# A change to a kernel

A Trainium2 kernel in raw Bass. Each change is traced through the code before it is run; then its result is given, and at the end why.

## The inputs

From the reference program:

~~~python
D_MODEL = 1024
BATCH = 1
SEQ = 256
DEPTH = 2
GRID_W = 64
CTX_LEN = 256
N_MOD = 6
HEAD_DIM = 64
N_DIR = 2
RMS_EPS = 1e-6
DN_HEADS = (3 * D_MODEL) // (8 * HEAD_DIM)
DN_HEAD_DIM = HEAD_DIM
DN_WIDTH = DN_HEADS * DN_HEAD_DIM
DN_CONV = 3
DN_CHUNK = 64
SW_Q_HEADS = (3 * D_MODEL) // (8 * HEAD_DIM)
SW_KV_HEADS = SW_Q_HEADS // 3
SW_HEAD_DIM = HEAD_DIM
SW_WIDTH = SW_Q_HEADS * SW_HEAD_DIM
SW_KV_WIDTH = SW_KV_HEADS * SW_HEAD_DIM
SW_WINDOW = 128
SW_BLOCK = 128
ROPE_THETA = 10000.0
NEG_INF = -1e30
HY_CH = D_MODEL - DN_WIDTH - SW_WIDTH
HY_ORDER = 2
HY_CONV = 3
HY_BANDS = 16
HY_EMB = 1 + 2 * HY_BANDS
HY_FFN = 64
HY_FAST_DECAY = 0.3
HY_SLOW_DECAY = 1.5
HY_TARGET = 1e-2
IN_SIZES = (3 * DN_WIDTH, DN_WIDTH, N_DIR * DN_HEADS, N_DIR * DN_HEADS, (HY_ORDER + 1) * HY_CH, SW_WIDTH, SW_KV_WIDTH, SW_KV_WIDTH)
N_IN = sum(IN_SIZES)
DENSE_FF = 256 * ((8 * D_MODEL // 3 + 255) // 256)
N_EXPERTS = 8
TOP_K = 2
EXPERT_FF = 7 * D_MODEL // 2
N_MOE = DEPTH // 2
~~~

The reference program's inputs, by name, type and shape:

~~~text
x: float32 [1, 256, 1024]
c: float32 [1, 1024]
ctx: float32 [1, 256, 1024]
c_ctx: float32 [1024]
w_mod: float32 [2, 1024, 6144]
b_mod: float32 [2, 6144]
norm_mix_g: float32 [2, 1024]
norm_ffn_g: float32 [2, 1024]
w_in: float32 [2, 1024, 2968]
dn_conv_w: float32 [2, 3, 1152]
dn_a_log: float32 [2, 2, 6]
dn_dt_bias: float32 [2, 2, 6]
dn_norm_g: float32 [2, 64]
hy_conv_w: float32 [2, 3, 768]
hy_w1: float32 [2, 33, 64]
hy_b1: float32 [2, 64]
hy_freq1: float32 [2, 64]
hy_w2: float32 [2, 64, 64]
hy_b2: float32 [2, 64]
hy_freq2: float32 [2, 64]
hy_w3: float32 [2, 64, 1024]
hy_b3: float32 [2, 1024]
hy_skip: float32 [2, 2, 256]
sw_sink: float32 [2, 6]
w_out: float32 [2, 1024, 1024]
ffn_w_gate: float32 [1, 1024, 2816]
ffn_w_up: float32 [1, 1024, 2816]
ffn_w_down: float32 [1, 2816, 1024]
moe_router: float32 [1, 1024, 8]
moe_w_gate: float32 [1, 8, 1024, 3584]
moe_w_up: float32 [1, 8, 1024, 3584]
moe_w_down: float32 [1, 8, 3584, 1024]
final_norm_g: float32 [1024]
~~~

## The kernel

This version passes the check below. Parts that the changes do not touch are left out, as marked.

~~~python
from contextlib import ExitStack
import numpy as np
import concourse.bass as bass
from concourse import mybir
P = 128
ALU = mybir.AluOpType
ACT = mybir.ActivationFunctionType
F32 = mybir.dt.float32
U32 = mybir.dt.uint32
X_AXIS = mybir.AxisListType.X
D_MODEL = 1024
SEQ = 256
N_TOK = 2 * SEQ
N_LAYERS = 2
HEAD = 64
DN_HEADS = 6
# ... lines 17 to 33 left out
PROBS = DIRS * DN_HEADS
# ... lines 35 to 37 left out
CHUNK = P
LEVELS = 7
# ... lines 40 to 52 left out
QUAD = 32
NARROW = 64
MOE_F = 4 * P
MOE_ROUNDS = FFN_EXPERT // MOE_F
(K_ID, K_ONE, K_BLK, K_INC, K_LVL, K_COS, K_SIN, K_ROT, K_BAND, K_IOTA, K_SUM, K_END) = np.cumsum(
    [0, P, P, P, 2 * P, 2 * LEVELS * P, SEQ, SEQ, P, 2 * N_TOK, P, 2]).tolist()
# ... lines 59 to 62 left out
def shape_constants():
# ... lines 64 to 70 left out
    for lv in range(LEVELS):
        b = 1 << lv
        same = (t[:, None] // (2 * b)) == (t[None] // (2 * b))
        fwd = same & (t[:, None] // b % 2 == 0) & (t[None] // b % 2 == 1)
        k[:, K_LVL + lv * P:K_LVL + (lv + 1) * P] = fwd
        k[:, K_LVL + (LEVELS + lv) * P:K_LVL + (LEVELS + lv + 1) * P] = fwd.T
# ... lines 77 to 108 left out
    both = np.stack([win, win], axis=1)
    both[0, 1] = 0.0
    h[:, H_WIN:H_WIN + 4 * HY_CH] = both.reshape(2, P, 2 * HY_CH).transpose(1, 0, 2).reshape(P, -1)
    return k, h
def build(nc, a, out):
    with ExitStack() as ctx:
# ... lines 115 to 118 left out
        ps = [ctx.enter_context(nc.psum_tensor(f"bank{i}", [P, 512], F32)) for i in range(8)]
# ... lines 120 to 147 left out
        hy, at = carve(0, HY_TILES, N_TOK)
        qT, at = carve(at, SW_TILES, N_TOK)
        kT, after_proj = carve(at, N_TOK)
        hc, at = carve(after_proj, H_END)
        w3, at = carve(at, 4 * HY_CH)
        w12, at = carve(at, P)
        kre, at = carve(at, 2, 2 * HY_CH)
        kim, at = carve(at, 2, 2 * HY_CH)
        hy_scratch = at
        kern, at = carve(at, 2, 2, 2 * HY_CH)
        hh1, at = carve(at, SEQ)
        hh2, at = carve(at, SEQ)
        htmp, at = carve(at, SEQ)
        htmp2, at = carve(at, SEQ)
        hnorm, at = carve(at, 2 * HY_CH)
        hskip, at = carve(at, 2 * HY_CH)
# ... lines 164 to 167 left out
        ut, at = carve(hy_scratch, 2, N_TOK)
        x1t, at = carve(at, 2, N_TOK)
        pre, at = carve(at, 2, N_TOK)
        pim, at = carve(at, 2, N_TOK)
        ptmp, at = carve(at, N_TOK)
        SC_BUFS, SC_BANKS = 3, (0, 1, 6)
        sc, at = carve(after_proj, SC_BUFS, N_TOK)
        pT, at = carve(at, 2, N_TOK)
        rot, at = carve(at, 4, SEQ)
        st, at = carve(at, SC_BUFS, 8)
        sqb, at = carve(at, 2, N_TOK)
        unit, at = carve(at, 2, N_TOK)
        ktok, at = carve(0, TT, DN_HEADS * HEAD)
        vtok, at = carve(at, TT, DN_HEADS * HEAD)
        gt, at = carve(at, TT, PROBS)
        bt, at = carve(at, TT, PROBS)
        gc, at = carve(at, TT, PROBS)
        eg, at = carve(at, TT, PROBS)
        gtmp, at = carve(at, TT, PROBS)
        gtmp2, at = carve(at, TT, PROBS)
        kds, at = carve(at, PROBS)
        Amat, at = carve(at, PROBS, CHUNK)
        Xm, at = carve(at, PROBS, CHUNK)
        XT, at = carve(at, PROBS, CHUNK)
        Bm, at = carve(at, PROBS, CHUNK)
        QK, at = carve(at, PROBS, CHUNK)
        egb, at = carve(at, 2 * PAIRS, CHUNK)
        kb, at = carve(at, 2 * PAIRS, CHUNK)
        state, at = carve(at, 2 * PAIRS, P)
        kd, at = carve(at, 2 * PAIRS, P)
        rhs, at = carve(at, PROBS, HEAD)
        Am, at = carve(at, PROBS, CHUNK)
        qd, at = carve(at, 2 * PAIRS, CHUNK)
        vnew = kb.rearrange("p a b -> p (a b)").rearrange("p (q d) -> p q d", q=PROBS)
        sil, at = carve(0, 2, N_TOK)
        act, at = carve(at, 2, 2, N_TOK)
        htok, at = carve(0, 2, D_MODEL)
        sel, at = carve(at, 2, PASSES + 1, P)
        selT, at = carve(at, PASSES + 1, SEQ)
        xg, at = carve(at, KT, P)
        msil, at = carve(at, MOE_F)
        matok, at = carve(at, MOE_F)
        aT, at = carve(at, 2, 4, P)
        ytok, at = carve(at, D_MODEL)
        selnow, at = carve(at, SEQ)
        gplace, at = carve(at, PASSES + 1)
        gpass, at = carve(at, 1)
        lg, at = carve(at, 2, 8)
        top, at = carve(at, 2, 8)
        tix, at = carve(at, 2, 8)
        tmp8, at = carve(at, 2, 8)
        mx, at = carve(at, 2, PASSES + 1)
        gx, at = carve(at, 2, PASSES + 1)
        rx, at = carve(at, 2, PASSES + 1)
        over8, at = carve(at, 8)
        incl8, at = carve(at, 8)
        hot8, at = carve(at, 8)
        prod8, at = carve(at, 2, 8)
        metaf, at = carve(at, 1 + EXTRA + PASSES)
        rxn, at = carve(at, 2, PASSES)
        wr, at = carve(at, KT, N_EXPERTS)
        meta = sb("meta", [P, 1 + EXTRA + PASSES], mybir.dt.int32)
        topi = sb("topi", [P, 2, 8], U32)
        rms_r, at = carve(0, N_TOK)
        rms_s, at = carve(at, N_TOK)
# ... lines 233 to 236 left out
        def XT_flat(i):
            return Xm.rearrange("p a b -> p (a b)")[:, i * N_TOK:(i + 1) * N_TOK] if i < 3 else \
                XT.rearrange("p a b -> p (a b)")[:, (i - 3) * N_TOK:(i - 2) * N_TOK]
# ... lines 240 to 287 left out
        am_ready, b_ready, b_copied = sem("am_ready"), sem("b_ready"), sem("b_copied")
        p_ready, x_done = sem("p_ready"), sem("x_done")
        r_ready, diff_ready = sem("r_ready"), sem("diff_ready")
        egb_ready, decay_ready = sem("egb_ready"), sem("decay_ready")
        kds_ready, kd_ready = sem("kds_ready"), sem("kd_ready")
# ... lines 293 to 344 left out
        def out_slot_loads(layer, j, s):
            cols = slice(j * 2 * P, (j + 1) * 2 * P)
# ... lines 347 to 446 left out
                    e = sp.value_load(meta[0:1, bass.ds(p + 1, 1)], min_val=0, max_val=N_EXPERTS - 1)
                    moe_pass(p + N_EXPERTS, e)
            sp.wait_ge(rows_out, 2)
            sp.dma_start(out[0].rearrange("(t p) n -> p t n", p=P),
                         hT[:, 0:4, :].rearrange("p (t k) n -> p t (k n)", t=2)).then_inc(out_done, 16)
            sp.wait_ge(out_done, 16)
        class Link:
            def __init__(self, eng, chain):
                self.eng, self.chain, self.n, self.phases, self.told = eng, chain, 0, 0, {}
            def __call__(self, ins):
                self.n += 1
                ins.then_inc(self.chain, 1)
                self.eng.wait_ge(self.chain, self.n)
            def later(self, ins):
                self.n += 1
                ins.then_inc(self.chain, 1)
                return self.n
            def end_phase(self):
                self.phases += 1
                self.eng.drain().then_inc(phase, 1)
                self.eng.wait_ge(phase, 4 * self.phases)
        STEP_TILES = [(0, 1), (1, 0), (2, 3), (3, 2)]
        GROUPS = [(g, g // 2, slice(3 * g, 3 * g + 3)) for g in range(4)]
        def col(q):
            return q // DN_HEADS * DN_HEADS + q % PAIRS * 2 + q // PAIRS % 2
        def cols3(g):
            return slice(col(3 * g), col(3 * g) + 2 * PAIRS - 1, 2)
        ended = []
        def three(b):
            return ps[b][:, 0:3 * P].rearrange("p (a b) -> p a b", a=3)
        def six(b):
            return ps[b][:, 0:DN_HEADS * HEAD].rearrange("p (a b) -> p a b", a=DN_HEADS)
        def seg(ap, lo):
            return ap[:, lo:N_TOK].rearrange("p (s t) -> p s t", t=SEQ)
        def mask(col, n=3):
            return con[:, col:col + P].unsqueeze(1).to_broadcast([P, n, P])
        def over(ap, n):
            return ap.unsqueeze(2).to_broadcast([P, ap.shape[1], n])
        def jobs(layer):
            lat = [(1, i, h, t) for i in range(SW_TILES) for h in range(2) for t in range(2)]
            return lat if layer == N_LAYERS - 1 else lat + [(0,) + j[1:] for j in lat]
        SIL0, A0, ADD0 = 2 * DENSE_ROUNDS, 2 * DENSE_ROUNDS, KT * DENSE_ROUNDS
        PRIME = 2
        ATT_BASE = [0, len(jobs(0))]
        def read_before(n):
            kinds = ["abv"] * 2 + [k for k, _ in in_tiles]
            mine = ("z", "q", "k")
# ... lines 494 to 499 stand in the diff
        def _(pe):
            link = Link(pe, None)
            T = nc.tensor
            s = 0
            def full(s):
                pe.wait_ge(slot_full[s % RING], landed[s])
            def rms(lo, m):
                for i in range(KT):
                    k = i // 2 + i % 2 * 4
                    pe.wait_ge(sq_dve if i % 2 else sq_act, 4 * m + i // 2 + 1)
                    last = T.matmul(ps[0][:, lo:N_TOK], ones, hT[:, k, lo:N_TOK], start=(i == 0), stop=(i == KT - 1))
                last.then_inc(sum_sq, 1)
            def modulated(m, k):
                if k in POOL_TILES:
                    pe.wait_ge(h_pool, len(POOL_TILES) * m + POOL_TILES.index(k) + 1)
                else:
                    pe.wait_ge(h_act, len(ACT_TILES) * m + ACT_TILES.index(k) + 1)
            pe.wait_ge(setup_in, 16 * 6)
            tok = hT[:, :, :].rearrange("p (t k) n -> p t (k n)", t=TT)
            for k in range(KT):
                for t in range(TT):
                    T.transpose(ps[k][:, t * P:(t + 1) * P], tok[:, t, k * P:(k + 1) * P], ident)
            link.end_phase()
            link.end_phase()
            T.transpose(ps[0][:, 0:3 * KT], vrow2[0:3 * KT, :], ident[0:3 * KT, 0:3 * KT])
            link.end_phase()
            link.end_phase()
            def fourier(dst, tab, src, lo=0):
                for f in range(2):
                    for t in range(2):
                        T.matmul(ps[dst + f][:, lo:N_TOK], hc[:, tab + t * SEQ + f * P:tab + t * SEQ + (f + 1) * P],
                                 src(t), start=(t == 0), stop=(t == 1))
            def filter_stage(layer, n):
                if n == 0:
                    pe.wait_ge(rows_in, ROW_LOADS * 16 * (layer + 1))
                    T.transpose(ps[1][:, 0:V_END], vrow[0:V_END, :], ident[0:V_END, 0:V_END])
                elif n == 2:
                    T.matmul(ps[0][0:HEAD, 0:SEQ], w12[0:33, 0:HEAD], hc[0:33, H_FEAT:H_FEAT + SEQ], start=True, stop=True)
                elif n == 5:
                    T.matmul(ps[0][0:HEAD, 0:SEQ], w12[0:HEAD, HEAD:P], hh1[0:HEAD, :], start=True, stop=True)
                elif n == 8:
                    for mt in range(2):
                        for d in range(2):
                            T.matmul(ps[2 * mt + d][:, :], hh2[0:HEAD + 1, mt * P:(mt + 1) * P],
                                     w3[0:HEAD + 1, d * 2 * HY_CH:(d + 1) * 2 * HY_CH], start=True, stop=True)
                elif n == 11:
                    for m, sq in enumerate([kre[:, 0], kre[:, 1], kim[:, 0], kim[:, 1]]):
# ... lines 547 to 551 left out
            def hyena(layer, lo):
                for tt in range(2):
                    for st_ in range(lo // SEQ, 2):
                        for i in range(2):
                            tok0 = st_ * SEQ + tt * P
                            at = slice(st_ * SEQ + i * P, st_ * SEQ + (i + 1) * P)
# ... lines 558 to 583 left out
            def attention(layer):
# ... lines 585 to 591 left out
                def scores(n):
                    lat, i, half, qt = todo[n]
                    rows_ = slice(half * HEAD, (half + 1) * HEAD)
# ... lines 595 to 608 left out
                def values(n):
                    lat, i, half, qt = todo[n]
                    rows_ = slice(half * HEAD, (half + 1) * HEAD)
# ... lines 612 to 637 left out
            def delta(layer, lo):
# ... lines 639 to 656 left out
                for i in range(4):
                    want_o = not (layer == N_LAYERS - 1 and i < 2)
                    G0, D0 = (layer * 4 + i) * 4, (layer * 4 + i) * DIRS
                    def rows_of(g, n):
                        h = col(3 * g + n) % DN_HEADS
                        tile = STEP_TILES[i][g // 2]
                        return slice(h % 2 * HEAD, (h % 2 + 1) * HEAD), h // 2, slice(tile * P, (tile + 1) * P)
                    for g, d, qs in GROUPS:
# ... lines 665 to 671 left out
                    for d in range(DIRS):
                        tile = STEP_TILES[i][d]
                        for j in range(PAIRS):
                            for half in range(2):
                                q = d * DN_HEADS + 2 * j + half
                                r_ = slice(half * HEAD, (half + 1) * HEAD)
                                last = T.matmul(ps[4 + d][r_, j * P:(j + 1) * P], bt[:, tile, q:q + 1].to_broadcast([P, HEAD]),
                                                ident, start=True, stop=True)
                        last.then_inc(beta_ready, 1)
                    def kq(g):
                        for n in range(3):
                            r_, j, c_ = rows_of(g, n)
                            last = T.matmul(ps[6 + g % 2][:, n * P:(n + 1) * P], qkv[r_, PAIRS + j, c_], qkv[r_, j, c_],
                                            start=True, stop=True)
                        last.then_inc(kq_ready, 1)
                    def kk(g):
                        for n in range(3):
                            r_, j, c_ = rows_of(g, n)
                            last = T.matmul(ps[4 + g % 2][:, n * P:(n + 1) * P], qkv[r_, PAIRS + j, c_],
                                            kb[r_, g // 2 * PAIRS + j, :], start=True, stop=True)
                        last.then_inc(kk_ready, 1)
                    kq(0)
                    kq(1)
                    pe.wait_ge(kb_ready, D0 + 2)
                    kk(0)
                    kk(1)
                    for g in (2, 3):
                        pe.wait_ge(qk_read, G0 + g - 1)
                        kq(g)
                    for g in (2, 3):
                        pe.wait_ge(a_ready, G0 + g - 1)
                        kk(g)
                    for d in range(DIRS):
                        pe.wait_ge(qk_read, G0 + d + 3)
                        cols = slice(STEP_TILES[i][d] * P, (STEP_TILES[i][d] + 1) * P)
                        for j in range(PAIRS):
                            last = T.matmul(ps[6 + d][:, j * P:(j + 1) * P], qkv[:, PAIRS + j, cols],
                                            state[:, d * PAIRS + j, :], start=True, stop=True)
                        last.then_inc(ks_ready, 1)
                    for g, d, qs in GROUPS:
                        pe.wait_ge(x0_ready, G0 + g + 1)
                        for n, q in enumerate(range(3 * g, 3 * g + 3)):
                            last = T.transpose(ps[g][:, n * P:(n + 1) * P], XT[:, q, :], ident)
                        last.then_inc(xt_turned, 1)
                    for lv in range(1, LEVELS):
                        for g, d, qs in GROUPS:
                            ix = lvl_index(layer, i, lv, g)
                            pe.wait_ge(am_ready, ix + 1)
                            if lv > 1:
                                pe.wait_ge(x_done, ix - 3)
# ... lines 722 to 729 stand in the diff
                            pe.wait_ge(b_copied, ix + 1)
                            if g >= 2:
                                pe.wait_ge(x_done, ix - 1)
                            elif lv == 1:
# ... lines 734 to 743 stand in the diff
                        for q in range(d * DN_HEADS, (d + 1) * DN_HEADS):
                            h = col(q) % DN_HEADS
                            last = T.matmul(ps[2 + d][:, h * HEAD:(h + 1) * HEAD], XT[:, q, :], rhs[:, col(q), :],
                                            start=True, stop=True)
                        last.then_inc(v_ready, 1)
                    for d in range(DIRS):
                        pe.wait_ge(vnew_ready, D0 + d + 1)
                        pe.wait_ge(kd_ready, D0 + d + 1)
                        if want_o:
                            pe.wait_ge(qd_ready, D0 + d + 1)
                            pe.wait_ge(qk_ready, G0 + 2 * d + 2)
                        for j in range(PAIRS):
                            if want_o:
                                T.matmul(ps[4 + d][:, j * P:(j + 1) * P], state[:, d * PAIRS + j, :],
                                         qd[:, d * PAIRS + j, :], start=True, stop=False, skip_group_check=True)
                                for half in range(2):
                                    q = d * DN_HEADS + half * PAIRS + j
                                    T.matmul(ps[4 + d][half * HEAD:(half + 1) * HEAD, j * P:(j + 1) * P],
                                             vnew[:, col(q), :], QK[:, q, :], start=False, stop=True, skip_group_check=True)
                            q = d * DN_HEADS + 2 * j
                            last = T.matmul(ps[6 + d][:, j * P:(j + 1) * P], kd[:, d * PAIRS + j, :],
                                            vnew[:, q:q + 2, :].rearrange("p a b -> p (a b)"), start=True, stop=True)
                        last.then_inc(out_ready, 1)
                link.end_phase()
                link.end_phase()
                for j in range(PAIRS):
                    T.matmul(ps[j][:, lo:N_TOK], blk, XT_flat(j)[:, lo:N_TOK], start=True, stop=True)
                link.end_phase()
                link.end_phase()
                link.end_phase()
            def gate_up(R, ft, sg, lo, first):
                if not first:
                    pe.wait_ge(act_ready, 2 * R + ft - 1)
                for which in range(2):
                    for k in range(KT):
                        if first and ft == which == 0:
                            modulated(1, k)
                        last = T.matmul(ps[2 * ft + which][:, lo:N_TOK], wide(sg + which)[:, k, ft * P:(ft + 1) * P],
                                        hT[:, k, lo:N_TOK], start=(k == 0), stop=(k == KT - 1))
                last.then_inc(gu_ready, 1)
            def down(R, par, sd, lo, first):
                pe.wait_ge(act_ready, 2 * R + 2)
                for d in range(KT):
                    if not (first and d < 4):
                        pe.wait_ge(down_added, KT * R + d - 3)
                    for ft in range(2):
                        last = T.matmul(ps[4 + d % 4][:, lo:N_TOK], deep(sd)[:, ft, d * P:(d + 1) * P],
                                        act[:, par, ft, lo:N_TOK], start=(ft == 0), stop=(ft == 1))
                    last.then_inc(down_ready, 1)
            for layer in range(N_LAYERS):
                last_layer = layer == N_LAYERS - 1
                lo = SEQ if last_layer else 0
                for j in range(MOD_SLOTS):
# ... lines 797 to 800 left out
                    for k in range(KT):
                        r_ = slice(k % 4 * QUAD, (k % 4 + 1) * QUAD)
                        last = T.matmul(ps[5 + b % 3][r_, j % 2 * 2 * P:(j % 2 + 1) * 2 * P], cs[:, k, :],
# ... lines 804 to 872 left out
                else:
# ... lines 874 to 913 left out
                    def expert(pi, narrow):
# ... lines 915 to 917 left out
                        def project(bank, j):
                            for h in range(2):
                                full_moe(j + h)
                                for k in range(4):
                                    for ct in range(2 if narrow else 1):
                                        r_ = slice(ct * NARROW, (ct + 1) * NARROW) if narrow else slice(0, P)
                                        c_ = slice(ct * 2 * P, (ct + 1) * 2 * P) if narrow else slice(0, MOE_F)
                                        last = T.matmul(ps[bank][r_, 0:c_.stop - c_.start], xg[:, 4 * h + k, r_],
                                                        half_k(S_MOE + j + h)[:, k, c_],
# ... lines 927 to 936 left out
                        def down(r, j):
# ... lines 938 to 940 left out
                            for h in range(2):
                                full_moe(j + h)
                                for f in range(2):
                                    for half in range(2):
                                        r_ = slice(half * NARROW, (half + 1) * NARROW) if narrow else slice(0, P)
                                        last = T.matmul(ps[4 + half][r_, :], aT[:, r % 2, 2 * h + f, 0:r_.stop - r_.start],
# ... lines 947 to 973 left out
                        for d in range(KT):
                            r_ = slice(d // 4 * NARROW, (d // 4 + 1) * NARROW) if narrow else slice(0, P)
                            last = T.matmul(ps[d // 2][:, d % 2 * SEQ:(d % 2 + 1) * SEQ], ytok[r_, d * P:(d + 1) * P],
                                            selnow[r_, :], start=True,
# ... lines 978 to 1002 left out
        def _(ac):
# ... lines 1004 to 1012 left out
            def modulated(which, lo, base):
                for k in ACT_TILES:
                    ac.wait_ge(normed, base + k + 1)
                    for st_ in range(lo // SEQ, 2):
                        cols = slice(st_ * SEQ, (st_ + 1) * SEQ)
# ... lines 1018 to 1022 left out
            for k in range(4, KT):
                link(A.copy(xT[:, k, :], ps[k][:, :]))
            link.end_phase()
            link.end_phase()
            link(A.copy(vcol2[:, :], ps[0][:, 0:3 * KT]))
# ... lines 1028 to 1039 left out
            def hyena(lo):
                link.end_phase()
                for t in range(2):
                    link(A.copy(ut[:, t, lo:N_TOK], ps[t][:, lo:N_TOK]))
# ... lines 1044 to 1046 left out
            def attention(layer):
# ... lines 1048 to 1060 left out
                def copies(n):
# ... lines 1062 to 1065 left out
                    A.copy(pT[:, n % 2, 0:nk * P], ps[2 + n % 2][:, 0:nk * P]).then_inc(turn_read, 1)
# ... lines 1067 to 1072 left out
                    A.activation(unit[:, i % 2, :], ps[7][:, :], ACT.Ln, bias=eps_col).then_inc(ln_ready, 1)
                    ac.wait_ge(ln_ready, m + 1)
                    A.activation(unit[:, i % 2, :], unit[:, i % 2, :], ACT.Exp, scale=-0.5).then_inc(unit_ready, 1)
                for it in range(len(todo) + 1):
                    if it < len(todo):
                        exps(it)
                    if it:
                        copies(it - 1)
                    if it % 2 == 1 and it // 2 < 2 * PAIRS:
                        units(it // 2)
                link.end_phase()
            def delta(layer, lo):
                link(A.activation(bt[:, :, :], abv[:, :, 12:24], ACT.Sigmoid))
                link.end_phase()
                link.end_phase()
                link(A.activation(gtmp[:, :, :], gtmp[:, :, :], ACT.Exp, scale=-1.0))
                link(A.activation(gtmp2[:, :, :], gtmp[:, :, :], ACT.Ln, bias=one_col))
                link(A.activation(rows[:, 0:12], rows[:, 0:12], ACT.Exp))
                link.end_phase()
                link.end_phase()
                link.end_phase()
                for t in range(TT):
                    link(A.copy(ktok[:, t, :], ps[2 * t][:, 0:3 * P]))
                link.end_phase()
                link.end_phase()
                link(A.copy(gc[:, :, :].rearrange("p a b -> p (a b)"), ps[0][:, 0:TT * PROBS]))
                link(A.activation(eg[:, :, :], gc[:, :, :], ACT.Exp))
                link.end_phase()
                for i in range(4):
                    G0, D0 = (layer * 4 + i) * 4, (layer * 4 + i) * DIRS
                    if i:
                        ac.wait_ge(state_ready, D0)
                    for g, d, qs in GROUPS:
                        r_ = slice(g % 2 * HEAD, (g % 2 + 1) * HEAD)
                        ac.wait_ge(r_ready, G0 + g + 1)
                        A.activation(egb[r_, d * PAIRS:(d + 1) * PAIRS, :], three(g)[r_, :, :],
                                     ACT.Exp).then_inc(egb_ready, 1)
                    for g, d, qs in GROUPS:
                        ac.wait_ge(diff_ready, G0 + g + 1)
                        A.activation(Amat[:, qs, :], Amat[:, qs, :], ACT.Exp).then_inc(decay_ready, 1)
                    A.activation(kds[:, :], kds[:, :], ACT.Exp).then_inc(kds_ready, 1)
                    for g, d, qs in GROUPS:
                        ac.wait_ge(xt_turned, G0 + g + 1)
                        A.copy(Xm[:, qs, :], three(g)).then_inc(xm_ready, 1)
                    for lv in range(1, LEVELS):
                        for g, d, qs in GROUPS:
                            ix = lvl_index(layer, i, lv, g)
# ... lines 1120 to 1126 stand in the diff
                        A.copy(vnew[:, d * DN_HEADS:(d + 1) * DN_HEADS, :], six(2 + d)).then_inc(vnew_ready, 1)
                link.end_phase()
                for j in range(PAIRS):
                    link(A.activation(XT_flat(j)[:, lo:N_TOK], hT[:, j, lo:N_TOK], ACT.Square))
                link.end_phase()
                link.end_phase()
                for j in range(PAIRS):
                    link(A.activation(XT_flat(j)[:, lo:N_TOK], ps[j][:, lo:N_TOK], ACT.Ln, scale=1.0 / HEAD,
                                      bias=eps_col))
                for j in range(PAIRS):
                    link(A.activation(XT_flat(j)[:, lo:N_TOK], XT_flat(j)[:, lo:N_TOK], ACT.Exp, scale=-0.5))
                link.end_phase()
                link.end_phase()
            def silus(R, ft, lo, first):
                ac.wait_ge(gu_ready, 2 * R + ft + 1)
                if not first:
                    ac.wait_ge(act_ready, 2 * R + ft - 1)
                A.activation(sil[:, ft, lo:N_TOK], ps[2 * ft][:, lo:N_TOK], ACT.Silu).then_inc(sil_ready, 1)
            n_normed = 0
            for layer in range(N_LAYERS):
                last_layer = layer == N_LAYERS - 1
                lo = SEQ if last_layer else 0
                for j in range(MOD_SLOTS):
                    b = j // 2
                    if j % 2:
                        ac.wait_ge(mod_ready, layer * MOD_SLOTS + j + 1)
                        A.copy(modr(b), ps[5 + b % 3][:, :]).then_inc(mod_copied, 1)
                    if 0 <= j - FILTER_FIRST < FILTER_STAGES:
                        filter_stage(j - FILTER_FIRST)
                link.end_phase()
                link.end_phase()
                rms(0, 2 * layer)
                modulated(0, 0, n_normed)
                n_normed += KT
                kinds = ["abv"] * 2 + [k for k, _ in in_tiles]
                for n in range(2, len(kinds)):
                    kind, i = in_tiles[n - 2]
                    if kind == "hy":
                        continue
                    if kind == "dn":
                        who, per, upto = read_before(n)
                        ac.wait_ge(who, layer * per + upto)
                        link(A.activation(qkv[:, i, :], qkv[:, i, :], ACT.Silu))
                        continue
                    ac.wait_ge(proj_ready, layer * len(kinds) + n + 1)
                    _, per, upto = read_before(n)
                    if kind == "z":
                        A.activation(zz[:, i, lo:N_TOK], ps[n % 4][:, lo:N_TOK], ACT.Silu).then_inc(copy_done, 1)
                    elif kind == "q":
                        A.copy(qT[:, i, lo:N_TOK], ps[n % 4][:, lo:N_TOK]).then_inc(copy_done, 1)
                    else:
                        A.copy(kT[:, :], ps[n % 4][:, :]).then_inc(copy_done, 1)
# ... lines 1179 to 1192 left out
                else:
                    link.end_phase()
                    for n in range(4):
                        link(A.copy(htok[:, n // 2, n % 2 * 512:(n % 2 + 1) * 512], ps[1 + n][:, :]))
# ... lines 1197 to 1203 left out
                    for b in range(6):
                        w = min(2, PASSES - 2 * b)
                        last = A.copy(selT[:, 2 * b:2 * b + w, :], ps[b][:, 0:w * SEQ].rearrange("p (a b) -> p a b", a=w))
# ... lines 1207 to 1214 left out
                    def fetch(pi):
                        A.copy(xg[:, 0:4, :], ps[6][:, :].rearrange("p (a b) -> p a b", a=4))
                        A.copy(xg[:, 4:8, :], ps[7][:, :].rearrange("p (a b) -> p a b", a=4)).then_inc(xg_ready, 1)
                    def copy_turn(pi, r, narrow):
# ... lines 1219 to 1223 left out
                        if narrow:
                            A.copy(aT[:, r % 2, :, 0:NARROW].rearrange("p (a f) n -> p f a n", f=2),
                                   ps[3][:, 0:2 * P].rearrange("p (f a n) -> p f a n", f=2, a=2)).then_inc(aT_ready, 1)
                        else:
                            A.copy(aT[:, r % 2, :, :],
                                   ps[3][:, :].rearrange("p (a b) -> p a b", a=4)).then_inc(aT_ready, 1)
                    def expert(pi, narrow):
# ... lines 1231 to 1240 left out
                        A.copy(selnow[:, :], selT[:, bass.ds(pi, 1), :].rearrange("p a b -> p (a b)"))
                        ac.wait_ge(slot_used, (pi + 1) * len(MOE_ORDER))
                        for half in range(2):
                            r_ = slice(half * NARROW, (half + 1) * NARROW) if narrow else slice(0, P)
                            A.copy(ytok[r_, half * 512:(half + 1) * 512], ps[4 + half][r_, :]).then_inc(y_copied, 1)
# ... lines 1246 to 1271 left out
            for k in range(4):
                for t in range(2):
                    link(A.copy(hT[:, 2 * t + k // 4, k % 4 * P:(k % 4 + 1) * P], ps[k][:, t * P:(t + 1) * P]))
# ... lines 1275 to 1277 left out
        def _(ve):
# ... lines 1279 to 1307 left out
            def filter_stage(n):
# ... lines 1309 to 1328 left out
                elif n == 12:
                    for mt in range(2):
                        tt(kre[:, mt], kern[:, mt, 0, :], kern[:, mt, 1, :], ALU.add)
                        tt(kern[:, mt, 1, :], kern[:, mt, 1, :], kern[:, mt, 0, :], ALU.subtract)
# ... lines 1333 to 1340 left out
            def hyena(lo):
# ... lines 1342 to 1345 left out
                for order in range(2):
                    link.end_phase()
                    for f in range(2):
                        o = slice(order * HY_CH, (order + 1) * HY_CH)
# ... lines 1350 to 1358 left out
                        tt(pi_, pi_, tm, ALU.subtract)
# ... lines 1360 to 1367 left out
            def attention(layer):
# ... lines 1369 to 1412 left out
                def outputs(n):
                    lat, i, half, qt = todo[n]
                    rows_ = slice(half * HEAD, (half + 1) * HEAD)
# ... lines 1416 to 1430 left out
            def delta(layer, lo):
# ... lines 1432 to 1457 left out
                for i in range(4):
                    G0, D0 = (layer * 4 + i) * 4, (layer * 4 + i) * DIRS
                    for g, d, qs in GROUPS:
                        tile = STEP_TILES[i][d]
                        end = P - 1 if d == 0 else 0
                        ve.wait_ge(egb_ready, G0 + g + 1)
                        for n, q in enumerate(range(3 * g, 3 * g + 3)):
                            V.tensor_scalar(Amat[:, q, :], ps[g][:, n * P:(n + 1) * P], gc[:, tile, col(q):col(q) + 1], 0.0,
                                            ALU.subtract, ALU.min)
                        V.tensor_tensor(kds[:, cols3(g)], three(g)[:, :, end:end + 1].rearrange("p a b -> p (a b)"),
                                        gc[:, tile, cols3(g)], ALU.subtract).then_inc(diff_ready, 1)
                    for d in range(DIRS):
                        cols = slice(STEP_TILES[i][d] * P, (STEP_TILES[i][d] + 1) * P)
                        ve.wait_ge(beta_ready, D0 + d + 1)
                        V.tensor_tensor(kb[:, d * PAIRS:(d + 1) * PAIRS, :], three(4 + d), qkv[:, PAIRS:2 * PAIRS, cols],
                                        ALU.mult).then_inc(kb_ready, 1)
                    def mask_scores(g):
                        ve.wait_ge(kq_ready, G0 + g + 1)
                        ve.wait_ge(decay_ready, G0 + g + 1)
                        V.tensor_tensor(QK[:, 3 * g:3 * g + 3, :], three(6 + g % 2), Amat[:, 3 * g:3 * g + 3, :],
                                        ALU.mult).then_inc(qk_read, 1)
                    def first_inverse(g):
                        qs = slice(3 * g, 3 * g + 3)
                        ve.wait_ge(kk_ready, G0 + g + 1)
                        V.tensor_tensor(Amat[:, qs, :], three(4 + g % 2), Amat[:, qs, :], ALU.mult).then_inc(a_ready, 1)
                        ve.wait_ge(a_ready, G0 + g + 1)
                        tt(XT[:, qs, :], Amat[:, qs, :], mask(K_LVL + g // 2 * LEVELS * P), ALU.mult)
                        V.tensor_tensor(XT[:, qs, :], mask(K_ID), XT[:, qs, :], ALU.subtract).then_inc(x0_ready, 1)
                    mask_scores(0)
                    mask_scores(1)
                    first_inverse(0)
                    first_inverse(1)
                    mask_scores(2)
                    mask_scores(3)
                    first_inverse(2)
                    first_inverse(3)
                    for d in range(DIRS):
                        tile = STEP_TILES[i][d]
                        qs = slice(d * DN_HEADS, (d + 1) * DN_HEADS)
                        ve.wait_ge(ks_ready, D0 + d + 1)
                        tt(rhs[:, qs, :], six(6 + d), over(eg[:, tile, qs], HEAD), ALU.mult)
                        tt(rhs[:, qs, :], vtok[:, tile, :].rearrange("p (a b) -> p a b", a=DN_HEADS), rhs[:, qs, :],
                           ALU.subtract)
                        V.tensor_tensor(rhs[:, qs, :], rhs[:, qs, :], over(bt[:, tile, qs], HEAD),
                                        ALU.mult).then_inc(rhs_ready, 1)
                    ve.wait_ge(egb_ready, G0 + 4)
                    for d in range(DIRS):
                        cols = slice(STEP_TILES[i][d] * P, (STEP_TILES[i][d] + 1) * P)
                        V.tensor_tensor(qd[:, d * PAIRS:(d + 1) * PAIRS, :], egb[:, d * PAIRS:(d + 1) * PAIRS, :],
                                        qkv[:, 0:PAIRS, cols], ALU.mult).then_inc(qd_ready, 1)
                    for lv in range(1, LEVELS):
# ... lines 1509 to 1518 stand in the diff
                        pd = slice(d * PAIRS, (d + 1) * PAIRS)
                        ve.wait_ge(out_ready, D0 + d + 1)
                        tile = STEP_TILES[i][d]
                        o_ = hT[:, 0:PAIRS, tile * P:(tile + 1) * P]
                        if i % 2 == 0 and not (layer == N_LAYERS - 1 and i < 2):
                            V.tensor_copy(o_, three(4 + d))
                        elif not (layer == N_LAYERS - 1 and i < 2):
                            V.tensor_tensor(o_, three(4 + d), o_, ALU.add)
                        for half in range(2):
                            r_ = slice(half * HEAD, (half + 1) * HEAD)
                            tt(state[r_, pd, r_], state[r_, pd, r_],
                               egb[r_, pd, end:end + 1].to_broadcast([HEAD, PAIRS, HEAD]), ALU.mult)
                            last = V.tensor_tensor(state[r_, pd, r_], three(6 + d)[r_, :, r_], state[r_, pd, r_], ALU.add)
                        last.then_inc(state_ready, 1)
                        ve.wait_ge(state_ready, D0 + d + 1)
                link.end_phase()
                link.end_phase()
                link.end_phase()
                link.end_phase()
                for j in range(PAIRS):
                    x_ = XT_flat(j)[:, lo:N_TOK]
                    link(V.scalar_tensor_tensor(out=x_, in0=x_, scalar=vcol[:, V_DNG:V_DNG + 1], in1=zz[:, j, lo:N_TOK],
                                                op0=ALU.mult, op1=ALU.mult))
                    tt(hT[:, j, lo:N_TOK], hT[:, j, lo:N_TOK], x_, ALU.mult)
                link.end_phase()
            def gated(R, ft, par, lo, first):
                ve.wait_ge(sil_ready, 2 * R + ft + 1)
                if not first:
                    ve.wait_ge(down_ready, KT * (R - 1))
                V.tensor_tensor(act[:, par, ft, lo:N_TOK], sil[:, ft, lo:N_TOK], ps[2 * ft + 1][:, lo:N_TOK],
                                ALU.mult).then_inc(act_ready, 1)
            def add_down(R, lo):
                for d in range(KT):
                    ve.wait_ge(down_ready, KT * R + d + 1)
                    for st_ in range(lo // SEQ, 2):
                        c = slice(st_ * SEQ, (st_ + 1) * SEQ)
                        last = V.scalar_tensor_tensor(out=xT[:, d, c], in0=ps[4 + d % 4][:, c],
                                                      scalar=mod[:, 5 * KT + d, st_:st_ + 1], in1=xT[:, d, c],
                                                      op0=ALU.mult, op1=ALU.add)
                    last.then_inc(down_added, 1)
            n_normed = 0
            for layer in range(N_LAYERS):
                last_layer = layer == N_LAYERS - 1
                lo = SEQ if last_layer else 0
                for n in range(FILTER_STAGES):
                    filter_stage(n)
                link.end_phase()
# ... lines 1566 to 1595 left out
                for n in range(KT):
                    ve.wait_ge(mix_ready, layer * KT + n + 1)
                    for st_ in range(lo // SEQ, 2):
                        c = slice(st_ * SEQ, (st_ + 1) * SEQ)
# ... lines 1600 to 1614 left out
                else:
# ... lines 1616 to 1621 left out
                    tt(tmp8[:, :, 0:1], top[:, :, 1:2], top[:, :, 0:1], ALU.subtract)
# ... lines 1623 to 1704 left out
            link.end_phase()
            link.end_phase()
            for k in range(4, KT):
                for t in range(2):
                    link(V.tensor_copy(hT[:, 2 * t + k // 4, k % 4 * P:(k % 4 + 1) * P], ps[k][:, t * P:(t + 1) * P]))
            ve.drain().then_inc(rows_out, 1)
            ended.append(link.phases)
        @block.gpsimd
        def _(po):
            link = Link(po, pool_chain)
            G = nc.gpsimd
            link(G.memset(vrow[:, :], 0.0))
            for _ in range(4):
                link.end_phase()
            def modulated(which, lo, m):
                for k in POOL_TILES:
                    po.wait_ge(normed, m * KT + k + 1)
                    for st_ in range(lo // SEQ, 2):
                        cols = slice(st_ * SEQ, (st_ + 1) * SEQ)
                        last = G.tensor_scalar(hT[:, k, cols], hT[:, k, cols], amul[:, which, k, st_:st_ + 1],
                                               mod[:, 3 * which * KT + k, st_:st_ + 1], ALU.mult, ALU.add)
                    last.then_inc(h_pool, 1)
            for layer in range(N_LAYERS):
                last_layer = layer == N_LAYERS - 1
                link(G.memset(hh2[HEAD:HEAD + 1, :], 1.0))
                for dst, src in row_loads(layer):
                    po.dma_start(dst, src).then_inc(rows_in, 16)
                for _ in range(FILTER_STAGES + 2):
                    link.end_phase()
                modulated(0, 0, 2 * layer)
                for _ in range(1 + HY_PHASES):
                    link.end_phase()
                link.end_phase()
                link.end_phase()
                for i in range(2 * PAIRS):
                    if i >= 2:
                        po.wait_ge(sum_ready, layer * 2 * PAIRS + i - 1)
                    G.tensor_tensor(sqb[:, i % 2, :], qkv[:, i, :], qkv[:, i, :], ALU.mult).then_inc(sq_ready, 1)
                link.end_phase()
                link(G.memset(state[:, :, :], 0.0))
                for _ in range(8):
                    link.end_phase()
                for i in range(4):
                    G0, D0 = (layer * 4 + i) * 4, (layer * 4 + i) * DIRS
                    po.wait_ge(kds_ready, layer * 4 + i + 1)
                    for d in range(DIRS):
                        tile = STEP_TILES[i][d]
                        qs = slice(d * DN_HEADS, (d + 1) * DN_HEADS)
# ... lines 1753 to 1758 stand in the diff
                            if lv > 1:
                                po.wait_ge(b_ready, ix - 3)
                            else:
                                po.wait_ge(a_ready, G0 + g + 1)
                            G.tensor_tensor(Am[:, qs, :], Amat[:, qs, :], mask(K_LVL + (d * LEVELS + lv) * P),
                                            ALU.mult).then_inc(am_ready, 1)
                        if lv == 1:
                            for g, d, qs in GROUPS:
                                po.wait_ge(qk_read, G0 + g + 1)
                                G.tensor_tensor(QK[:, qs, :], QK[:, qs, :], mask(K_INC + d * P),
                                                ALU.mult).then_inc(qk_ready, 1)
                link.end_phase()
                for _ in range(4):
                    link.end_phase()
                link.end_phase()
                if last_layer:
                    po.dma_start(wr[:, :, :], a["moe_router"][0].rearrange("(k p) e -> p k e", p=P)).then_inc(router_in, 16)
                modulated(1, SEQ if last_layer else 0, 2 * layer + 1)
                for _ in range(9 if last_layer else 1):
                    link.end_phase()
            for _ in range(2):
                link.end_phase()
            ended.append(link.phases)
        assert len(set(ended)) == 1, ended
_NAMES = ["x", "c", "ctx", "c_ctx", "w_mod", "b_mod", "norm_mix_g", "norm_ffn_g", "w_in", "dn_conv_w", "dn_a_log",
          "dn_dt_bias", "dn_norm_g", "hy_conv_w", "hy_w1", "hy_b1", "hy_freq1", "hy_w2", "hy_b2", "hy_freq2", "hy_w3",
          "hy_b3", "hy_skip", "sw_sink", "w_out", "ffn_w_gate", "ffn_w_up", "ffn_w_down", "moe_router", "moe_w_gate",
          "moe_w_up", "moe_w_down", "final_norm_g"]
def kernel(**inputs):
    import concourse.bacc as bacc
    from concourse.bass_utils import run_bass_kernel_spmd
    nc = bacc.Bacc("TRN2", target_bir_lowering=False, num_devices=1)
    arrays, aps = {}, {}
    k_con, k_hy = shape_constants()
    tensors = {n: np.ascontiguousarray(inputs[n]) for n in _NAMES}
    tensors["k_con"], tensors["k_hy"] = k_con, k_hy
    for name, t in tensors.items():
        arrays[f"in_{name}"] = t
        aps[name] = nc.dram_tensor(f"in_{name}", t.shape, mybir.dt.from_np(t.dtype), kind="ExternalInput").ap()
    out = nc.dram_tensor("out", (1, SEQ, D_MODEL), F32, kind="ExternalOutput").ap()
    build(nc, aps, out)
    r = run_bass_kernel_spmd(nc, [arrays], core_ids=[0])
    return r.results[0]["out"]
~~~

## The check

Each version is built for the chip and then run in the instruction-level simulator with its race detector on. The run must end, and the outputs must be finite and agree with the reference within bounds. A version can fail by a data race, a semaphore race, a deadlock, NaN or inf, wrong values, a read of memory that it has not written, or a refusal by the build. The simulator fills memory that was never written with NaN and refuses most reads of bytes that still belong to an earlier tile. The race detector takes semaphore waits and drains, with what follows from them, as order. Queue order serves between TensorE's matmuls and transposes, except in the row-tile case below; on another engine it does not order a compute instruction's write after an earlier compute instruction's read, whatever the distance. It also counts as data races, when nothing orders them, two engines on one PSUM bank and 32-partition quadrant, reads included; two matmuls from different row tiles of one tiling mode into one bank and quadrant; and two Pool instructions in which different Q7 cores both read or both write the same 16 partitions, the cores being counted from each operand's start partition. A wait on an engine's compute instruction covers its earlier compute instructions. Most reads of SBUF or PSUM bytes last written under another tensor's name are refused, padding included.

## Change 1, to the kernel above

~~~diff
--- before.py
+++ after.py
@@ -494,6 +494,15 @@
             per = [sum(k not in mine for k in kinds), sum(k in mine for k in kinds)]
             who = kinds[n] in mine
             return (copy_done if who else conv_done), per[who], sum((k in mine) == who for k in kinds[:n + 1])
+        def split(lv):
+            return (2 << lv) <= CHUNK // 2
+        def halves_of(lv):
+            if not split(lv):
+                return [slice(0, CHUNK)]
+            return [slice(0, CHUNK // 2), slice(CHUNK // 2, CHUNK)]
+        def blocks(b, r_):
+            w = r_.stop - r_.start
+            return ps[b][r_, 0:3 * w].rearrange("p (a b) -> p a b", a=3)
         def lvl_index(layer, i, lv, g):
             return ((layer * 4 + i) * (LEVELS - 1) + lv - 1) * 4 + g
         @block.tensor
@@ -722,8 +731,9 @@
                             else:
                                 pe.wait_ge(xm_ready, G0 + g + 1)
                             for n, q in enumerate(range(3 * g, 3 * g + 3)):
-                                last = T.matmul(ps[g][:, n * P:(n + 1) * P], Am[:, q, :], Xm[:, q, :],
-                                                start=True, stop=True)
+                                for r_ in halves_of(lv):
+                                    last = T.matmul(blocks(g, r_)[:, n, :], Am[:, q, r_], Xm[:, q, r_],
+                                                    start=True, stop=True)
                             last.then_inc(b_ready, 1)
                         for g, d, qs in GROUPS:
                             ix = lvl_index(layer, i, lv, g)
@@ -734,10 +744,12 @@
                                 pe.wait_ge(rhs_ready, D0 + 2)
                             for n, q in enumerate(range(3 * g, 3 * g + 3)):
                                 if lv < LEVELS - 1:
-                                    T.matmul(ps[4 + g % 2 * 2][:, n * P:(n + 1) * P], XT[:, q, :], Bm[:, q, :],
-                                             start=True, stop=True)
-                                last = T.matmul(ps[5 + g % 2 * 2][:, n * P:(n + 1) * P], Bm[:, q, :], XT[:, q, :],
-                                                start=True, stop=True)
+                                    for r_ in halves_of(lv):
+                                        T.matmul(blocks(4 + g % 2 * 2, r_)[:, n, :], XT[:, q, r_], Bm[:, q, r_],
+                                                 start=True, stop=True)
+                                for r_ in halves_of(lv):
+                                    last = T.matmul(blocks(5 + g % 2 * 2, r_)[:, n, :], Bm[:, q, r_], XT[:, q, r_],
+                                                    start=True, stop=True)
                             last.then_inc(p_ready, 1)
                     for d in range(DIRS):
                         pe.wait_ge(x_done, lvl_index(layer, i, LEVELS - 1, 2 * d + 1) + 1)
@@ -1120,7 +1132,9 @@
                             ac.wait_ge(b_ready, ix + 1)
                             if lv > 1:
                                 ac.wait_ge(p_ready, ix - 3)
-                            A.copy(Bm[:, qs, :], three(g)).then_inc(b_copied, 1)
+                            for r_ in halves_of(lv):
+                                last = A.copy(Bm[r_, qs, r_], blocks(g, r_))
+                            last.then_inc(b_copied, 1)
                             ac.wait_ge(b_copied, ix + 1)
                     for d in range(DIRS):
                         ac.wait_ge(v_ready, D0 + d + 1)
@@ -1509,10 +1523,12 @@
                         for g, d, qs in GROUPS:
                             ix = lvl_index(layer, i, lv, g)
                             ve.wait_ge(p_ready, ix + 1)
-                            if lv < LEVELS - 1:
-                                V.tensor_tensor(Xm[:, qs, :], Xm[:, qs, :], three(4 + g % 2 * 2), ALU.subtract)
-                            V.tensor_tensor(XT[:, qs, :], XT[:, qs, :], three(5 + g % 2 * 2),
-                                            ALU.subtract).then_inc(x_done, 1)
+                            for r_ in halves_of(lv):
+                                if lv < LEVELS - 1:
+                                    V.tensor_tensor(Xm[r_, qs, r_], Xm[r_, qs, r_], blocks(4 + g % 2 * 2, r_), ALU.subtract)
+                                last = V.tensor_tensor(XT[r_, qs, r_], XT[r_, qs, r_], blocks(5 + g % 2 * 2, r_),
+                                                       ALU.subtract)
+                            last.then_inc(x_done, 1)
                             ve.wait_ge(x_done, ix + 1)
                     for d in range(DIRS):
                         end = P - 1 if d == 0 else 0
@@ -1753,6 +1769,7 @@
                         G.tensor_tensor(kd[:, d * PAIRS:(d + 1) * PAIRS, :].rearrange("p a (b c) -> p (a b) c", b=2),
                                         ktok[:, tile, :].rearrange("p (a b) -> p a b", a=DN_HEADS),
                                         over(kds[:, qs], HEAD), ALU.mult).then_inc(kd_ready, 1)
+                    G.memset(Bm[:, :, :], 0.0)
                     for lv in range(1, LEVELS):
                         for g, d, qs in GROUPS:
                             ix = lvl_index(layer, i, lv, g)
~~~

### Trace

1. The hunks in order.
- Helpers: `split`, `halves_of` and `blocks(b, r_)`, a view of rows `r_` and the first 3·w columns of bank b.
- PE, first product: `Am`, `Xm` into banks 0-3, per half; one `b_ready` per group.
- PE, second products: `XT`, `Bm` into banks 4-7, per half; one `p_ready` per group.
- ACT: `Bm` copy from bank g, per half; one `b_copied` per group.
- DVE: `Xm` and `XT` updates from banks 4-7, per half; one `x_done` per group.
- Pool: `G.memset(Bm[:, :, :], 0.0)` once per step i, after the `kd` products.

2. Helper values. `CHUNK` is 128 and `LEVELS` is 7, so lv runs 1 to 6. `(2 << lv) <= 64` gives 4, 8, 16, 32, 64 true for lv 1 to 5; lv=6 gives 128, false. At lv 6 `halves_of` returns `[slice(0, 128)]`, and `blocks(b, slice(0,128))` is `ps[b][0:128, 0:384]` as [128, 3, 128], which equals `three(b)`. For lv 1 to 5 it is [64, 3, 64] over columns 0:192 on partitions 0-63 or 64-127. The last level is thus the old code.

3. Is the dropped off-diagonal part really zero? The level mask is `same = t // (2b)` equality with b = 1 << lv. For lv 5, 2b = 64, so `Am` couples only positions inside one 64-block; the transposed mask for d=1 does the same. `XT` starts as `mask(K_ID)` minus `Amat` under the level-0 mask, which couples pairs. `Xm` is its full transpose, copied on all 128 rows and columns by `A.copy(Xm[:, qs, :], three(g))`. By induction X before level lv is block diagonal with block size 2^lv, at most 32 at lv 5. `Am.T @ Xm` then lies in the two 64-blocks, and so do both second products. The mathematics closes.

4. First product, lv=1, g=0, n=0. For `r_` = 64:128: `lhsT = Am[:, 0, 64:128]` has K=128, M=64; `rhs = Xm[:, 0, 64:128]` has N=64; output is `ps[0][64:128, 0:64]`. The result is rows 64-127, columns 64-127 of the product, at n·64 inside the bank. n=2 ends at column 192. Shapes agree, and the output start 64 is a legal column tile in the Trainium skill's tensor-engine page. The kernel already writes `ps[4 + d][r_, ...]` with K=128 and M=64 for beta.

5. Can two halves in one bank damage each other? Both have K=128 on rows 0-127, so there is no pair of different row tiles. They write disjoint quadrants, 0-1 and 2-3. Per the Trainium skill's PSUM page, `first_mm` clears bits of the bank only on the quadrants written, and data stays. Each matmul has `start=True, stop=True`, so no partial sum is open. Nothing is lost.

6. `Bm` contents. The ACT copies at lv 1 to 5 write `Bm[0:64, qs, 0:64]` and `Bm[64:128, qs, 64:128]`. PE then reads `Bm[:, q, r_]` on all 128 partitions, including the off-diagonal 64×64. Who writes those bytes? The memset covers all 128 partitions, 12 problems and 128 columns. At lv=6 the copy fills `Bm` with real off-diagonal values, so zeroing is needed again at the next i; the memset stands inside `for i in range(4)`, before the level loop. Present.

7. Is the memset ordered before the first ACT write and PE read? After it on Pool comes the `Am` product with `.then_inc(am_ready, 1)`. PE: `pe.wait_ge(am_ready, ix + 1)`, then the first product and `b_ready`; ACT: `ac.wait_ge(b_ready, ix + 1)`, then the copy. At layer 0, i=0, lv=1, g=0, ix=0: `am_ready` ≥ 1 comes from a Pool compute instruction after the memset, and a wait on an engine's compute instruction covers its earlier compute instructions. PE's `Bm` read waits further, on `b_copied` ≥ 1. For g=3 the chain is the same with 4. Closed.

8. Is the memset ordered after the previous step's readers and writers? At i=1, layer 0, Pool passes `po.wait_ge(kds_ready, 2)`. ACT raises that only after `ac.wait_ge(state_ready, 2)`. DVE raises `state_ready` after `out_ready` for its d, and PE's `out_ready` increments follow all level-6 matmuls reading `Bm`. ACT's own level-6 copies precede its `kds` exponent on ACT, whose completion covers them. At i=3, `kds_ready` ≥ 4 and `state_ready` ≥ 6 give the same. At i=0 the phase ends, each a drain from every participant, separate older use of the arena, and `kds_ready` adds the current step's first ACT work. The race is excluded.

9. Pool neighbours. `kd` product before and `Am` product after touch neither `Bm` nor overlapping bytes. All start at partition 0, so the Q7 split is the same. The memset goes to SBUF, which Pool may write.

10. ACT copy. `Bm[r_, qs, r_]` is [64, 3, 64] from the same shape; start partitions are 0 or 64 on both sides. `last.then_inc(b_copied, 1)` sits on the second half, and the wait covers the first. For lv > 1, `p_ready` ≥ ix − 3 means index ix − 4, the same group one level earlier, has finished reading `Bm`. The rows read at lv 1 to 5 are columns 0:192, all written in step 4; at lv 6, 0:384 are all written. No stale packed layout is read across levels.

11. Second products. For lv=1, g=0, half 1: `XT[:, 0, 64:128]` against `Bm[:, 0, 64:128]` into `ps[4][64:128, 0:64]`, then `Bm` against `XT` into bank 5. g=1 uses banks 6, 7; g=2 reuses 4, 5 after `x_done` ≥ ix − 1, index ix − 2, which is g=0. At lv=3, bank 4 for g=0 was last read by DVE for g=2 of lv=2; PE's first-product loop for g=2 has already waited `x_done` for that. At lv=6 only bank 5 or 7 is written. `last` is always the final matmul in program order, so one `p_ready` per group remains.

12. DVE. For each half, `Xm[r_, qs, r_]` minus PSUM `blocks(...)` at the same start partition; one SBUF and one PSUM input, so neither the two-PSUM-input limit nor the two-SBUF-quadrant hang applies. The four instructions write disjoint bytes. `x_done` is on the last, covering the first three, and `ve.wait_ge(x_done, ix + 1)` still follows. At lv 6 `Xm` is not updated and not read afterwards. Could PE still be reading `XT` or `Xm` when DVE writes? `p_ready` ≥ ix + 1 covers the group's own first and second products. Closed.

13. Counts and names: each of `b_ready`, `b_copied`, `p_ready`, `x_done` still rises once per group and level. `r_` and `last` are reassigned before each use in the printed neighbours, and `blocks` does not collide with `block`.

14. Weighing. The algebra holds through lv 5, lv 6 is unchanged, and no printed line leaves an order open. The riskiest new access is the Pool memset of `Bm`: it is closed behind by `state_ready` to `kds_ready` and ahead by `am_ready` to `b_ready`. The forecast is a pass.

Verdict before the run: it passes the check (chance of passing: 92 in 100).

### Result

The version passed the check.

## Why change 1 passed

A near version failed with a data race:

~~~text
RaceCondition: Serialization hazard (Pool instruction with Q7 core 4 writing SBUF partitions 64-79 then Pool instruction with Q7 core 0 writing SBUF partitions 64-79): the earlier instruction is Pool instruction #40 and engine Pool is only synchronized with Pool instructions through #38 when the current instruction issues; two Q7 cores both reading, or both writing, the same 16 SBUF partitions at the same time can corrupt data and hang the Pool engine (seen on trn2 hardware). Make the Pool engine wait for the earlier instruction's completion before it issues the current one.
Earlier instruction:
[cut]
~~~

From that version to this one:

~~~diff
--- before.py
+++ after.py
@@ -1770,6 +1770,5 @@
                                         ktok[:, tile, :].rearrange("p (a b) -> p a b", a=DN_HEADS),
                                         over(kds[:, qs], HEAD), ALU.mult).then_inc(kd_ready, 1)
-                    for r_, c_ in (halves_of(1), halves_of(1)[::-1]):
-                        G.memset(Bm[r_, :, c_], 0.0)
+                    G.memset(Bm[:, :, :], 0.0)
                     for lv in range(1, LEVELS):
                         for g, d, qs in GROUPS:
~~~

The change computes levels 1 to 5 only on the two 64-blocks, so the rest of `Bm`, which the matmuls still read across all 128 partitions, must hold finite values: it meets zeros of `XT`, which cancel anything finite but not NaN. `G.memset(Bm[:, :, :], 0.0)` supplies that, and it is where the change could most easily break. It is one Pool instruction starting at partition 0, as its Pool neighbours do, so each Q7 core keeps the same 16 partitions throughout.

The near version zeroed only the off-diagonal blocks, with `Bm[r_, :, c_]` for `halves_of(1)` paired with its reverse: first partitions 0-63, then 64-127. Cores are counted from the operand's start partition, so in the second memset core 0 writes partitions 64-79. The message names core 4 writing 64-79 earlier and core 0 afterwards, with Pool synchronized only through #38 while the earlier instruction is #40. The later instruction is that second memset, the only one in the differing lines that puts core 0 on 64-79; the earlier one, cut from the message, is likely a full-partition Pool write such as the `kd` product. The rule comes from the check's statement and the message.

Ordering against other engines holds through `kds_ready` behind and `am_ready`, then `b_ready`, ahead. The algebra holds because at lv 5 the mask couples positions only within a 64-block.

On a chip. No chip run of this version is shown, and a pass in the simulator leaves that open.

The trace in hindsight. The forecast was right. Step 9 met the deciding rule: "All start at partition 0, so the Q7 split is the same"; steps 6 to 8 settle the zeroing and its order.

Step 10 could be doubted in "For lv > 1, `p_ready` ≥ ix − 3 means index ix − 4, the same group one level earlier, has finished reading `Bm`" only if taken as the full count of earlier levels; recounted, a value of ix − 3 is reached by the increment of index ix − 4, so the words stand. Step 6 is false in "so zeroing is needed again at the next i": `first_inverse` rewrites `XT` in full at each step with zeros outside the 64-blocks, so the finite level-6 values left in `Bm` are multiplied by zero; what the matmuls need there is finite contents. The repeated memset is harmless and the forecast does not depend on it.

Step 8's appeal to phases at i=0 leans partly on the left-out arena and phase lines. The pass settles that doubt for the simulator only.

To carry over. When a change adds a Pool instruction on a partition subrange, count its Q7 cores from the operand's start partition and compare with unsynchronized Pool neighbours; when products shrink to blocks, check who has written, with finite values, what full-height matmuls still read.
